# A change to a kernel

A Trainium2 kernel in Tile. Each change is traced through the code before it is run; then its result is given, and at the end why.

## The inputs

From the reference program:

~~~python
D_MODEL = 1024
BATCH = 1
SEQ = 2048
DEPTH = 2
CHUNK = 64
HEAD_DIM = 64
D_MIX = D_MODEL
A_WIDTH = D_MIX // 4
R_WIDTH = 3 * D_MIX // 8
F_WIDTH = 3 * D_MIX // 8
A_GROUPS = A_WIDTH // HEAD_DIM
R_HEADS = R_WIDTH // HEAD_DIM
F_HEADS = F_WIDTH // HEAD_DIM
A_BLOCK = 128
Q_BLOCK = 128
ROPE_THETA = 10000.0
EPS = 1e-6
A_COLS = 3 * A_WIDTH
R_COLS = 4 * R_WIDTH
F_COLS = 4 * F_WIDTH + F_HEADS
D_IN = A_COLS + R_COLS + F_COLS
kernel_name = "hybrid_gmlp_retention_fox_block"
_drawn_inputs = setup_inputs
def setup_inputs(seed: int = 0) -> dict:
    key = jax.random.key(seed)
    ks = jax.random.split(key, 9)
    f32 = jnp.float32
    x = jax.random.normal(ks[0], (BATCH, SEQ, D_MODEL), f32)
    pre_gain = 1.0 + 0.02 * jax.random.normal(ks[1], (DEPTH, D_MODEL), f32)
    post_gain = 1.0 + 0.02 * jax.random.normal(ks[2], (DEPTH, D_MODEL), f32)
    w_in = jax.random.normal(ks[3], (DEPTH, D_MODEL, D_IN), f32) * (D_MODEL ** -0.5)
    b_forget = 3.0 + 0.5 * jax.random.normal(ks[4], (DEPTH, F_HEADS), f32)
    a_norm_gain = 1.0 + 0.02 * jax.random.normal(ks[5], (DEPTH, A_GROUPS, HEAD_DIM), f32)
    a_spatial_w = jax.random.normal(ks[6], (DEPTH, A_GROUPS, A_BLOCK, A_BLOCK), f32) * (A_BLOCK ** -0.5)
    a_spatial_b = 1.0 + 0.02 * jax.random.normal(ks[7], (DEPTH, A_GROUPS, A_BLOCK), f32)
    w_out = jax.random.normal(ks[8], (DEPTH, D_MIX, D_MODEL), f32) * (D_MIX ** -0.5)
    return {"x": x, "pre_gain": pre_gain, "post_gain": post_gain, "w_in": w_in,
            "b_forget": b_forget, "a_norm_gain": a_norm_gain, "a_spatial_w": a_spatial_w,
            "a_spatial_b": a_spatial_b, "w_out": w_out}
def setup_inputs(seed=0):
    import zlib
    import numpy as np
    out = dict(_drawn_inputs(seed))
    spreads = {}
    factors = {}
    for name, (base, spread) in spreads.items():
        noise = np.random.default_rng([zlib.crc32(name.encode()), seed]).standard_normal(out[name].shape)
        drawn = base * np.exp(spread * noise) if base else spread * noise
        out[name] = __import__('jax').numpy.asarray(drawn.astype(out[name].dtype))
    for name, factor in factors.items():
        out[name] = (out[name] * factor).astype(out[name].dtype)
    return out
~~~

## The kernel

This version passes the check below.

~~~python
from contextlib import ExitStack
import numpy as np
import concourse.bass as bass
import concourse.tile as tile
from concourse import mybir
from concourse._compat import with_exitstack
from concourse.masks import make_identity
F32 = mybir.dt.float32
F32R = mybir.dt.float32r
AF = mybir.ActivationFunctionType
ALU = mybir.AluOpType
AX = mybir.AxisListType
PSUM = bass.MemoryType.PSUM
DRAM = bass.MemoryType.DRAM
P = 128
SEQ = 2048
DM = 1024
NT = SEQ // P
KT = DM // P
HD = 64
NSB = 4
EPS = 1e-6
BIG = 1e30
NU = 27
LEAD = 20
PRE = 14
TLEAD = 3
POOL_EVERY = 4
NS = 2
class Background:
    def __init__(self):
        self.active = []
    def add(self, gen):
        try:
            next(gen)
            self.active.append(gen)
        except StopIteration:
            pass
    def tick(self):
        for gen in list(self.active):
            try:
                next(gen)
            except StopIteration:
                self.active.remove(gen)
    def drain(self):
        while self.active:
            self.tick()
def wait(n):
    for _ in range(n):
        yield
@with_exitstack
def trunk(ctx, tc, a, out):
    nc = tc.nc
    mm = nc.tensor.matmul
    depth = a["w_in"].shape[0]
    const = ctx.enter_context(tc.tile_pool(name="const", bufs=1))
    dram = ctx.enter_context(tc.tile_pool(name="dram", bufs=1, space=DRAM))
    ps = ctx.enter_context(tc.tile_pool(name="ps", bufs=1, space=PSUM))
    big = ctx.enter_context(tc.tile_pool(name="big", bufs=4))
    tp = ctx.enter_context(tc.tile_pool(name="tp", bufs=2))
    up = ctx.enter_context(tc.tile_pool(name="up", bufs=NU))
    ctx.enter_context(tc.manual_schedule())
    bg = Background()
    def U(name, dt=F32):
        return up.tile([P, 1024], dt, name=name, tag="u")
    BANKS = {"S": (512, NS), "B": (512, 6 - NS), "D": (512, 2)}
    def bank(name, tag):
        n, bufs = BANKS[tag]
        return ps.tile([P, n], F32, name=name, tag=tag, bufs=bufs)
    def big_tile(name, dt=F32):
        return big.tile([P, KT, 512], dt, name=name, tag="big")
    def small(name, shape, bufs=4):
        return tp.tile(shape, F32, name=name, tag=name, bufs=bufs)
    def heads(ap):
        return ap.rearrange("p (h d) -> p h d", d=HD)
    ident = const.tile([P, P], F32, name="ident")
    make_identity(nc, ident)
    mhalf = const.tile([P, 2], F32, name="mhalf")
    nc.vector.memset(mhalf, -0.5)
    def load_const(name, shape, src):
        t = const.tile(shape, F32, name=name)
        nc.sync.dma_start(out=t, in_=src)
        return t
    def bcast(src, n, tag):
        t = const.tile([P, n], F32, name=tag, tag=tag)
        nc.sync.dma_start(out=t, in_=src.partition_broadcast(P))
        return t
    def load_gain(src):
        t = U("gain")
        nc.sync.dma_start(out=t, in_=src.partition_broadcast(P))
        return t
    def load_x(src):
        x = U("x")
        nc.sync.dma_start(out=x, in_=src)
        return x
    def rstd_of(pieces, junk):
        ss = small("ss", [P, 2])
        rs = small("rs", [P, 1])
        for i, (ap, c) in enumerate(pieces):
            nc.scalar.activation(out=junk[:, c], in_=ap, func=AF.Square, accum_out=ss[:, i:i + 1])
        sm = ss[:, 0:1]
        if len(pieces) == 2:
            nc.gpsimd.tensor_tensor(out=rs, in0=ss[:, 0:1], in1=ss[:, 1:2], op=ALU.add)
            sm = rs
        nc.gpsimd.tensor_scalar(out=rs, in0=sm, scalar1=1.0 / DM, scalar2=EPS, op0=ALU.mult, op1=ALU.add)
        nc.gpsimd.tensor_tensor(out=rs, in0=rs, in1=mhalf[:, 0:1], op=ALU.pow)
        return rs
    def norm(x, gain, hT, t, lag, tag):
        h = U("h")
        rs = rstd_of([(x, slice(0, DM))], h)
        nc.vector.scalar_tensor_tensor(out=h, in0=x, scalar=rs, in1=gain, op0=ALU.mult, op1=ALU.mult)
        yield from wait(lag)
        for g in range(2):
            pt = bank("pt", tag)
            for k in range(4):
                kk = 4 * g + k
                nc.tensor.transpose(pt[:, k * P:(k + 1) * P], h[:, kk * P:(kk + 1) * P], ident)
            nc.scalar.copy(out=hT[t // 4][:, 4 * g:4 * g + 4, (t % 4) * P:(t % 4 + 1) * P],
                           in_=pt.rearrange("p (k c) -> p k c", c=P))
            if g == 0:
                yield
    def split(src, on_pool=False):
        t = U("HL", F32R)
        n = 1
        for d in src.shape[1:]:
            n *= d
        H, L = t[:, 0:n], t[:, 512:512 + n]
        v = (lambda ap: ap) if len(src.shape) == 2 else (lambda ap: ap.rearrange("p (k c) -> p k c", c=src.shape[2]))
        nc.scalar.copy(out=v(H), in_=src)
        eng = nc.gpsimd if on_pool else nc.vector
        eng.tensor_tensor(out=v(L), in0=src, in1=v(H), op=ALU.subtract)
        return H, L
    def weight_gen(pieces, dst, pool=lambda k: True):
        pend = []
        for k in range(KT + 2):
            if k < KT:
                if k % 2 == 0:
                    f2 = U("wf")
                f = f2[:, (k % 2) * 512:(k % 2 + 1) * 512]
                off = 0
                for src, w in pieces:
                    ap = src[k]
                    o_ = f[:, off:off + w]
                    if len(ap.shape) == 3:
                        o_ = o_.rearrange("p (c e) -> p c e", c=ap.shape[1])
                    nc.sync.dma_start(out=o_, in_=ap)
                    off += w
                pend.append(f[:, :off])
            if k > 1:
                dst.append(split(pend[k - 2], on_pool=pool(k)))
            yield
    def in_proj(l, hT, w0, next_norm):
        w_in = a["w_in"][l].rearrange("(k p) e -> k p e", p=P)
        rz = w_in[:, :, 768:2304].rearrange("k p (c e) -> k p c e", c=4)
        az = w_in[:, :, 0:768].rearrange("k p (c e) -> k p c e", c=3)
        chunks = [("v", [(w_in[:, :, 3072:3456], 384), (w_in[:, :, 3840:3846], 6)]),
                  ("g", [(w_in[:, :, 3456:3840], 384)]),
                  ("q", [(w_in[:, :, 2304:2688], 384)]), ("k", [(w_in[:, :, 2688:3072], 384)])]
        chunks += [(("a", m), [(az[:, :, :, m * P:(m + 1) * P], 384)]) for m in range(2)]
        chunks += [(("r", m), [(rz[:, :, :, m * P:(m + 1) * P], 512)]) for m in range(3)]
        W = [w0] + [[] for _ in chunks[1:]]
        qk = [[dram.tile([2, 2, HD, SEQ], F32, name=f"qk{l}{w}{m}") for m in range(3)] for w in range(2)]
        vscr = dram.tile([SEQ, 6, P], F32, name=f"vscr{l}")
        cscr = dram.tile([6, SEQ], F32, name=f"cscr{l}")
        gscr = [dram.tile([512, 384], F32, name=f"gscr{l}{s}") for s in range(NSB)]
        y = [dram.tile([512, DM], F32, name=f"y{l}{s}") for s in range(NSB)]
        lg = const.tile([P, 6, NT], F32, name="lg", tag="lg")
        bf = bcast(a["b_forget"][l], 6, "bf")
        qbds = tp.tile([P, 2, 2, P], F32, name="qbds", tag="qbds", bufs=1)
        nc.gpsimd.memset(qbds, 0.0)
        def qk_post(which, m, b, z):
            zt = U("zHL", F32R)
            zH, zL = zt[:, 0:512], zt[:, 512:1024]
            if which == 0:
                nc.scalar.activation(out=zH, in_=z, func=AF.Copy, scale=-0.125)
                nc.vector.scalar_tensor_tensor(out=zL, in0=z, scalar=-0.125, in1=zH, op0=ALU.mult, op1=ALU.subtract)
            else:
                nc.scalar.copy(out=zH, in_=z)
                nc.vector.tensor_tensor(out=zL, in0=z, in1=zH, op=ALU.subtract)
            for e in range(2):
                for i, zz in enumerate((zH, zL)):
                    nc.sync.dma_start(out=qk[which][m][e, i, :, b * 512:(b + 1) * 512],
                                      in_=zz[e * HD:(e + 1) * HD, :].bitcast(F32))
        def qk_chunks(hs):
            for which in range(2):
                ci = 2 + which
                for b in range(4):
                    nxt = []
                    wg = None
                    for m in range(3):
                        z = bank("z", "D")
                        c = slice(m * P, (m + 1) * P)
                        if m == 0 and b == 3:
                            wg = weight_gen(chunks[ci + 1][1], W[ci + 1], lambda k: k % 3 > 0)
                            next(wg)
                            next(wg)
                        for k in range(KT):
                            wH, wL = W[ci][k]
                            H, L = hs[k]
                            mm(z, lhsT=wH[:, c], rhs=H, start=(k == 0), stop=False)
                            mm(z, lhsT=wH[:, c], rhs=L, start=False, stop=False)
                            mm(z, lhsT=wL[:, c], rhs=H, start=False, stop=(k == KT - 1))
                            if m == 2 and (which, b) != (1, 3):
                                nxt.append(split(hT[(b + 1) % 4][:, k]))
                            elif m == 2 and k == 4:
                                nxt = token_split(0)
                            if wg and (m == 2 or (k % 4 == 3 and len(W[ci + 1]) < 4)):
                                next(wg, None)
                            bg.tick()
                        qk_post(which, m, b, z)
                    hs = nxt
            return hs
        def v_post(t, z):
            vv = tp.tile([P, 6, 2, HD], F32R, name="vv", tag="w3", bufs=3)
            zv = heads(z[:, 0:384])
            nc.scalar.copy(out=vv[:, :, 0], in_=zv)
            nc.vector.tensor_tensor(out=vv[:, :, 1], in0=zv, in1=vv[:, :, 0], op=ALU.subtract)
            nc.vector.tensor_tensor(out=lg[:, :, t], in0=z[:, 384:390], in1=bf, op=ALU.add)
            nc.sync.dma_start(out=vscr[t * P:(t + 1) * P].rearrange("p h d -> p (h d)"),
                              in_=vv.rearrange("p h i d -> p (h i d)").bitcast(F32))
            if t == NT - 1:
                yield from cum_forget()
            yield
        def cum_forget():
            lgf = lg.rearrange("p h t -> p (h t)")
            e1 = tp.tile([P, 96], F32, name="e1", tag="at")
            nc.scalar.activation(out=e1, in_=lgf, func=AF.Abs)
            nc.scalar.activation(out=e1, in_=e1, func=AF.Exp, scale=-1.0)
            nc.scalar.activation(out=e1, in_=e1, func=AF.Ln, bias=1.0)
            nc.vector.scalar_tensor_tensor(out=lgf, in0=lgf, scalar=0.0, in1=e1, op0=ALU.min, op1=ALU.subtract)
            yield from wait(16)
            pt = bank("ct", "B")
            nc.tensor.transpose(pt[:96, :P], lgf, ident)
            lt = tp.tile([96, P], F32, name="lt", tag="at")
            nc.scalar.copy(out=lt, in_=pt[:96, :P])
            cs = tp.tile([96, P], F32, name="cs", tag="kT")
            nc.vector.tensor_tensor_scan(out=cs, data0=lt, data1=lt, initial=0.0, op0=ALU.add, op1=ALU.bypass)
            yield from wait(4)
            pt = bank("ct2", "B")
            mm(pt[:96, 0:1], lhsT=tri, rhs=cs[:, P - 1:P])
            off = small("off", [96, 1], bufs=1)
            nc.scalar.copy(out=off, in_=pt[:96, 0:1])
            nc.vector.tensor_scalar(out=cs, in0=cs, scalar1=off, scalar2=None, op0=ALU.add)
            nc.sync.dma_start(out=cscr.rearrange("h (t p) -> (h t) p", p=P), in_=cs)
        def g_post(t, z):
            th = tp.tile([P, 384], F32, name="th", tag="w3", bufs=3)
            nc.scalar.activation(out=th, in_=z[:, :384], func=AF.Tanh, scale=0.5)
            nc.vector.scalar_tensor_tensor(out=th, in0=th, scalar=1.0, in1=z[:, :384],
                                           op0=ALU.add, op1=ALU.mult)
            nc.sync.dma_start(out=gscr[t // 4][(t % 4) * P:(t % 4 + 1) * P, :], in_=th)
            yield
        state = {}
        def r_post(m, t, z):
            if t == 0:
                state["s"] = tp.tile([P, P], F32, name="sbd", tag="sbd")
                nc.gpsimd.memset(state["s"], 0.0)
            sbd = state["s"]
            zc = z[:, 0:256].rearrange("p (c d) -> p c d", d=32)
            w3 = tp.tile([P, 4, 256], F32, name="w3", tag="w3", bufs=3)
            t1, t2, rot = w3[:, 0], w3[:, 1], w3[:, 2]
            half = lambda ap, i: ap.rearrange("p (c s d) -> p c s d", s=2, d=32)[:, :, i]
            bc = lambda tab, n: tab[:, t].unsqueeze(1).to_broadcast([P, n, 32])
            nc.vector.tensor_tensor(out=t1.rearrange("p (c d) -> p c d", d=32), in0=zc, in1=bc(cos, 8), op=ALU.mult)
            nc.vector.tensor_tensor(out=t2.rearrange("p (c d) -> p c d", d=32), in0=zc, in1=bc(sin, 8), op=ALU.mult)
            nc.gpsimd.tensor_tensor(out=half(rot, 0), in0=half(t1, 0), in1=half(t2, 1), op=ALU.subtract)
            nc.gpsimd.tensor_tensor(out=half(rot, 1), in0=half(t1, 1), in1=half(t2, 0), op=ALU.add)
            v = tp.tile([P, P], F32, name="v", tag="v")
            nc.scalar.copy(out=v, in_=z[:, 256:384])
            th = tp.tile([P, P], F32, name="rth", tag="rth")
            nc.scalar.activation(out=th, in_=z[:, 384:512], func=AF.Tanh, scale=0.5)
            g = tp.tile([P, P], F32, name="rg", tag="rg")
            nc.vector.scalar_tensor_tensor(out=g, in0=th, scalar=1.0, in1=z[:, 384:512], op0=ALU.add, op1=ALU.mult)
            kd = tp.tile([P, P], F32, name="kd", tag="kd")
            nc.gpsimd.tensor_tensor(out=heads(kd), in0=heads(rot[:, 128:256]),
                                    in1=kdec[:, 2 * m:2 * m + 2].unsqueeze(2).to_broadcast([P, 2, HD]), op=ALU.mult)
            yield from wait(4)
            pt = bank("pt", "B")
            nc.tensor.transpose(pt[:, 0:P], rot[:, 0:P], ident)
            nc.tensor.transpose(pt[:, P:2 * P], rot[:, P:2 * P], ident)
            kT = tp.tile([P, P], F32, name="kT", tag="kT")
            nc.scalar.copy(out=kT, in_=pt[:, P:2 * P])
            qbd = qbds[:, t % 2]
            nc.scalar.copy(out=qbd[0:HD, 0], in_=pt[0:HD, 0:P])
            nc.scalar.copy(out=qbd[HD:P, 1], in_=pt[HD:P, 0:P])
            qd = tp.tile([P, P], F32, name="qd", tag="qd")
            nc.vector.tensor_tensor(out=qd, in0=pt[:, 0:P], in1=qdec[:, m], op=ALU.mult)
            yield from wait(2)
            sc = bank("sc", "B")
            mm(sc[:, 0:256], lhsT=kT, rhs=qbd.rearrange("p h i -> p (h i)"))
            kv = sc[:, 256:384]
            if t < NT - 1:
                mm(kv, lhsT=kd, rhs=v)
            at = tp.tile([P, 2, P], F32, name="at", tag="at")
            nc.vector.tensor_tensor(out=at, in0=sc[:, 0:256].rearrange("p (h i) -> p h i", i=P),
                                    in1=dmat[:, 2 * m:2 * m + 2], op=ALU.mult)
            o = bank("o", "B")
            mm(o[:, 0:P], lhsT=qd, rhs=sbd, start=True, stop=False)
            yield from wait(2)
            mm(o[:, 0:HD], lhsT=at[:, 0], rhs=v[:, 0:HD], start=False, stop=False)
            mm(o[:, HD:P], lhsT=at[:, 1], rhs=v[:, HD:P], start=False, stop=True)
            if t < NT - 1:
                for e in range(2):
                    r = slice(e * HD, (e + 1) * HD)
                    nc.vector.scalar_tensor_tensor(out=sbd[r, r], in0=sbd[r, r], scalar=sdec[r, m:m + 1],
                                                   in1=kv[r, r], op0=ALU.mult, op1=ALU.add)
            yield
            mv = small("mv", [P, 2, 2])
            for e in range(2):
                bs = small("bs", [P, 6])
                nc.vector.bn_stats(out=bs, in_=o[:, e * HD:(e + 1) * HD])
                nc.vector.bn_aggr(out=mv[:, e], in_=bs)
            hr = small("hr", [P, 2])
            nc.gpsimd.tensor_scalar(out=hr, in0=mv[:, :, 1], scalar1=4.0, scalar2=4.0 * EPS, op0=ALU.mult, op1=ALU.add)
            nc.gpsimd.tensor_tensor(out=hr, in0=hr, in1=mhalf, op=ALU.pow)
            yield from wait(4)
            yr = tp.tile([P, P], F32, name="yr", tag="yr")
            for e in range(2):
                c = slice(e * HD, (e + 1) * HD)
                nc.vector.tensor_scalar(out=yr[:, c], in0=o[:, c], scalar1=mv[:, e, 0:1], scalar2=hr[:, e:e + 1],
                                        op0=ALU.subtract, op1=ALU.mult)
            nc.gpsimd.tensor_tensor(out=yr, in0=yr, in1=g, op=ALU.mult)
            yield
            nc.sync.dma_start(out=y[t // 4][(t % 4) * P:(t % 4 + 1) * P, 256 + m * P:256 + (m + 1) * P], in_=yr)
        def a_setup():
            ws = U("ws")
            wsT = ws[:, 0:512].rearrange("p (g i) -> p g i", g=4)
            ag = ws[:, 512:768]
            wsl = tp.tile([P, 512], F32, name="wsl", tag="w3", bufs=3)
            nc.sync.dma_start(out=wsl.rearrange("p (g j) -> p g j", g=4), in_=a["a_spatial_w"][l].rearrange("g i j -> i g j"))
            bs2 = const.tile([P, 4], F32, name="bs2", tag="bs2")
            nc.sync.dma_start(out=bs2, in_=a["a_spatial_b"][l].rearrange("g i -> i g"))
            nc.sync.dma_start(out=ag, in_=a["a_norm_gain"][l].rearrange("g d -> (g d)").partition_broadcast(P))
            state["ag"] = ag
            state["ws"] = wsT, bs2
            yield from wait(8)
            pt = bank("pt", "B")
            for gi in range(4):
                c = slice(gi * P, (gi + 1) * P)
                nc.tensor.transpose(pt[:, c], wsl[:, c], ident)
            nc.scalar.activation(out=ws[:, 0:512], in_=pt, func=AF.Copy, scale=0.5)
            for gi in range(4):
                nc.gpsimd.memset(wsT[64:128, gi, 0:64], 0.0)
            nc.gpsimd.tensor_scalar(out=bs2, in0=bs2, scalar1=0.5, scalar2=None, op0=ALU.mult)
        def a_post(m, t, z):
            s, r = divmod(t, 4)
            if r == 0:
                state["vu"] = U("vu")
            vn, ug = (state["vu"][:, i * 512:(i + 1) * 512].rearrange("p (e r d) -> p e r d", e=2, r=4) for i in range(2))
            uv = tp.tile([P, 256], F32, name="uv", tag="at")
            nc.scalar.activation(out=uv, in_=z[:, 0:256], func=AF.Gelu_apprx_tanh)
            th = tp.tile([P, P], F32, name="rth", tag="rth")
            nc.scalar.activation(out=th, in_=z[:, 256:384], func=AF.Tanh, scale=0.5)
            g = tp.tile([P, P], F32, name="rg", tag="rg")
            nc.vector.scalar_tensor_tensor(out=g, in0=th, scalar=1.0, in1=z[:, 256:384], op0=ALU.add, op1=ALU.mult)
            nc.gpsimd.tensor_tensor(out=ug[:, :, r], in0=heads(uv[:, 0:P]), in1=heads(g), op=ALU.mult)
            mv = small("mv", [P, 2, 2])
            for e in range(2):
                bs = small("bs", [P, 6])
                nc.vector.bn_stats(out=bs, in_=uv[:, P + e * HD:P + (e + 1) * HD])
                nc.vector.bn_aggr(out=mv[:, e], in_=bs)
            hr = small("hr", [P, 2])
            nc.gpsimd.tensor_scalar(out=hr, in0=mv[:, :, 1], scalar1=EPS, scalar2=None, op0=ALU.add)
            nc.gpsimd.tensor_tensor(out=hr, in0=hr, in1=mhalf, op=ALU.pow)
            yield from wait(3)
            for e in range(2):
                nc.vector.tensor_scalar(out=vn[:, e, r], in0=uv[:, P + e * HD:P + (e + 1) * HD],
                                        scalar1=mv[:, e, 0:1], scalar2=hr[:, e:e + 1],
                                        op0=ALU.subtract, op1=ALU.mult)
            nc.gpsimd.tensor_tensor(out=vn[:, :, r], in0=vn[:, :, r], in1=heads(state["ag"][:, m * P:(m + 1) * P]), op=ALU.mult)
            if r < 3:
                return
            yield from wait(3)
            wsT, bs2 = state["ws"]
            sc = bank("sc", "B")
            for e in range(2):
                mm(sc[:, e * 256:(e + 1) * 256], lhsT=wsT[:, 2 * m + e], rhs=vn[:, e].rearrange("p r d -> p (r d)"))
            yield
            ya = tp.tile([P, 512], F32, name="ya", tag="w3", bufs=3)
            for e in range(2):
                nc.vector.scalar_tensor_tensor(
                    out=ya.rearrange("p (r e d) -> p r e d", r=4, e=2)[:, :, e],
                    in0=sc[:, e * 256:(e + 1) * 256].rearrange("p (r d) -> p r d", d=HD),
                    scalar=bs2[:, 2 * m + e:2 * m + e + 1], in1=ug[:, e], op0=ALU.add, op1=ALU.mult)
            nc.sync.dma_start(out=y[s][:, m * P:(m + 1) * P].rearrange("(r p) c -> p r c", p=P),
                              in_=ya.rearrange("p (r c) -> p r c", r=4))
        def token_split(t):
            return [split(hT[t // 4][:, 4 * g:4 * g + 4, (t % 4) * P:(t % 4 + 1) * P]) for g in range(2)]
        loads = FoxLoads(l, qk, vscr, cscr)
        fx = None
        cur = token_split(0)
        for ci in (0, 1, 4, 5, 6, 7, 8):
            kind, pieces = chunks[ci]
            n = sum(w for _, w in pieces)
            wg = weight_gen(chunks[ci + 1][1], W[ci + 1]) if ci + 1 < len(chunks) else None
            last = ci == len(chunks) - 1
            if ci == 4:
                cur = qk_chunks(cur)
            if kind == ("a", 0):
                bg.add(a_setup())
            for t in range(NT):
                if wg and t >= 3:
                    next(wg, None)
                nxt = []
                z = bank("z", "D")
                if ci == 0 and next_norm:
                    next_norm(t)
                for k in range(KT):
                    H, L = cur[k // 4]
                    wH, wL = W[ci][k]
                    c = slice((k % 4) * P, (k % 4 + 1) * P)
                    mm(z[:, :n], lhsT=H[:, c], rhs=wH[:, :n], start=(k == 0), stop=False)
                    mm(z[:, :n], lhsT=H[:, c], rhs=wL[:, :n], start=False, stop=False)
                    mm(z[:, :n], lhsT=L[:, c], rhs=wH[:, :n], start=False, stop=(k == KT - 1))
                    if ci == 1 and t == NT - 1:
                        nxt.append(split(hT[0][:, k]))
                    elif k == 0 and not (last and t == NT - 1):
                        nxt = token_split((t + 1) % NT)
                    bg.tick()
                    if fx and k % 2 and fx.chunks < PRE and t >= 10:
                        fx.s_step()
                        fx.e_step()
                cur = nxt
                if kind == "v":
                    bg.add(v_post(t, z))
                elif kind == "g":
                    bg.add(g_post(t, z))
                elif kind[0] == "r":
                    bg.add(r_post(kind[1], t, z))
                else:
                    bg.add(a_post(kind[1], t, z))
                if last:
                    if t == 3:
                        loads.kv(0)
                        loads.issue(2)
                    if t == 7:
                        loads.q(0)
                        loads.c(0)
                        loads.issue(4)
                        fx = Fox(loads, gscr, y)
                    if t == 11:
                        loads.kv(1)
                        loads.issue(2)
        bg.drain()
        return fx, y
    class FoxLoads:
        def __init__(self, l, qk, vscr, cscr):
            self.qk, self.vscr, self.cscr = qk, vscr, cscr
            self.K, self.V, self.Q, self.C = {}, {}, {}, {}
            self.queue = []
        def kv(self, h):
            if h >= 6:
                return
            m, e = divmod(h, 2)
            t = big_tile("kv", F32R)
            K = t[:, 0:4].rearrange("p c n -> p (c n)")
            V = t[:, 4:8].rearrange("p c (b d) -> p (c b) d", d=P)
            self.queue.append((K, self.qk[1][m][e].rearrange("i d t -> (i d) t")))
            self.queue.append((V, self.vscr[:, h].rearrange("(t p) d -> p t d", p=P)))
            self.K[h], self.V[h] = K, V
        def q(self, h):
            if h >= 6:
                return
            m, e = divmod(h, 2)
            t = big_tile("q", F32R)
            Q = [t[:, 4 * i:4 * i + 4].rearrange("p c n -> p (c n)") for i in range(2)]
            for i in range(2):
                for d in range(2):
                    self.queue.append((Q[i][d * HD:(d + 1) * HD], self.qk[0][m][e, i]))
            self.Q[h] = Q
        def issue(self, n=1):
            for _ in range(min(n, len(self.queue))):
                o, i = self.queue.pop(0)
                nc.gpsimd.dma_start(out=o, in_=i)
        def c(self, h):
            if h >= 6:
                return
            self.C[h] = []
            for b in range(2):
                t = U("cbc")
                nc.sync.dma_start(out=t, in_=self.cscr[h, b * 1024:(b + 1) * 1024].partition_broadcast(P))
                self.C[h].append(t)
    class Fox:
        def __init__(self, loads, gscr, y):
            self.ld, self.gscr, self.y = loads, gscr, y
            self.S = [(h, s, r, c) for h in range(6) for s in range(NSB) for r in range(4) for c in range(s + 1)]
            self.V = [(h, s, j) for h in range(6) for s in range(NSB) for j in range(4 * s + 4)]
            self.si = 0
            self.chunks = 0
            self.cols = 0
            self.vcols = 0
            self.vi = 0
            self.ti = 0
            self.rows = {}
            self.exps = []
            self.den = {}
            self.rd = {}
            self.T = {}
            self.o2 = {}
            self.low = None
            self.cbds = {}
            self.diag = [(h, s, r) for h in range(6) for s in range(NSB) for r in range(4)]
        def cbd_step(self):
            if not self.diag:
                return
            h, s, r = self.diag.pop(0)
            n = (r + 1) * P
            cbd = tp.tile([P, 512], F32, name="cbd", tag="w3", bufs=3)
            nc.gpsimd.affine_select(out=cbd[:, :n], in_=self.ld.C[h][s // 2][:, (s % 2) * 512:(s % 2) * 512 + n],
                                    pattern=[[-1, n]], compare_op=ALU.is_ge, fill=BIG, base=r * P, channel_multiplier=1)
            self.cbds[h, s, r] = cbd
        def s_step(self):
            if self.si >= len(self.S):
                return
            h, s, r, c = self.S[self.si]
            self.si += 1
            self.chunks += 1
            self.cols += 512 if c < s else (r + 1) * P
            if h > 0 and (s, r, c) == (0, 2, 0):
                self.ld.q(h + 1)
            K, Q = self.ld.K[h], self.ld.Q[h]
            n = 512 if c < s else (r + 1) * P
            qc = slice((4 * s + r) * P, (4 * s + r + 1) * P)
            if c == 0:
                if r == 0:
                    self.den[h, s] = small("den", [P, 4, 2], bufs=6)
                self.prev = 3e38
                if (h, s, r) not in self.cbds:
                    self.cbd_step()
            S = bank("S", "S")
            kc = slice(c * 512, c * 512 + n)
            mm(S[:, :n], lhsT=Q[0][:, qc], rhs=K[:, kc], start=True, stop=False)
            mm(S[:, :n], lhsT=Q[1][:, qc], rhs=K[:, kc], start=False, stop=True)
            if c % 2 == 0 and c < s:
                self.tile = U("row")
                row = self.tile[:, 0:512]
            elif c % 2:
                row = self.tile[:, 512:1024]
            elif r % 2 == 0:
                self.shared = U("row")
                row = self.shared[:, 0:512]
            else:
                row = self.shared[:, 512:1024]
            cb = self.cbds.pop((h, s, r)) if c == s else self.ld.C[h][c // 2][:, (c % 2) * 512:(c % 2 + 1) * 512]
            mn = small("mn", [P, 1], bufs=12)
            nc.vector.tensor_tensor_reduce(out=row[:, :n], in0=S[:, :n], in1=cb[:, :n],
                                           scale=1.0, scalar=self.prev, op0=ALU.add, op1=ALU.min, accum_out=mn)
            self.prev = mn
            self.rows[h, s, r, c] = row
            if c % 2:
                self.exps.append([self.tile[:, :512 + n], None, self.den[h, s][:, r, c // 2:c // 2 + 1]])
            elif c == s:
                self.exps.append([row[:, :n], None, self.den[h, s][:, r, c // 2:c // 2 + 1]])
            if c == s:
                for e in self.exps:
                    e[1] = e[1] or mn
                self.cbd_step()
        def e_step(self):
            if self.exps and self.exps[0][1] is not None:
                row, mn, den = self.exps.pop(0)
                nc.scalar.activation(out=row, in_=row, func=AF.Exp, scale=-1.0, bias=mn, accum_out=den)
        def t_step(self):
            if self.ti >= len(self.V):
                return
            h, s, j = self.V[self.ti]
            r0 = max(0, j - 4 * s)
            c0 = r0 * P
            T = bank("T", "B")
            for r in range(r0, 4):
                nc.tensor.transpose(T[:, r * P:(r + 1) * P], self.rows[h, s, r, j // 4][:, (j % 4) * P:(j % 4 + 1) * P], ident)
            t = U("PHL", F32R)
            PH, PL = t[:, 0:512], t[:, 512:1024]
            if POOL_EVERY and self.ti % POOL_EVERY == POOL_EVERY - 1:
                Ts = U("Ts")
                nc.scalar.copy(out=Ts[:, c0:512], in_=T[:, c0:])
                nc.gpsimd.tensor_scalar(out=PH[:, c0:], in0=Ts[:, c0:512], scalar1=1.0, scalar2=0.0, op0=ALU.mult, op1=ALU.add)
                nc.gpsimd.tensor_tensor(out=PL[:, c0:], in0=Ts[:, c0:512], in1=PH[:, c0:], op=ALU.subtract)
                self.T[self.ti] = PH, PL
                self.ti += 1
                return
            nc.scalar.copy(out=PH[:, c0:], in_=T[:, c0:])
            self.low = lambda: nc.vector.tensor_tensor(out=PL[:, c0:], in0=T[:, c0:], in1=PH[:, c0:], op=ALU.subtract)
            self.T[self.ti] = PH, PL
            self.ti += 1
        def l_step(self):
            if self.low:
                self.low()
            self.low = None
        def v_step(self):
            h, s, j = self.V[self.vi]
            m, e = divmod(h, 2)
            PH, PL = self.T.pop(self.vi)
            c0 = max(0, j - 4 * s) * P
            if j == 0:
                self.acc = bank("acc", "D")
            V = self.ld.V[h]
            mm(self.acc[:, c0:], lhsT=V[:, j], rhs=PH[:, c0:], start=(j == 0), stop=False)
            mm(self.acc[:, c0:], lhsT=V[:, j], rhs=PL[:, c0:], start=False, stop=(j == 4 * s + 3))
            self.vi += 1
            if j == 4 * s + 3:
                bg.add(self.finish(h, s, self.acc))
        def finish(self, h, s, acc):
            m, e = divmod(h, 2)
            if e == 0 and s % 2 == 0:
                self.o2[s // 2] = U("o2")
            o2 = self.o2[s // 2][:, (s % 2) * 512:(s % 2 + 1) * 512]
            yield
            lo = tp.tile([HD, 512], F32, name="lo", tag="w3", bufs=3)
            nc.scalar.copy(out=lo, in_=acc[HD:P, :])
            nc.vector.tensor_tensor(out=o2[e * HD:(e + 1) * HD], in0=acc[0:HD, :], in1=lo, op=ALU.add)
            if e == 0:
                self.rd[s] = small("rd", [P, 2, 4], bufs=6)
            rd = self.rd[s]
            den = self.den.pop((h, s))
            nc.vector.tensor_reduce(out=rd[:, e], in_=den[:, :, 0:s // 2 + 1], op=ALU.add, axis=AX.X)
            if e == 0:
                return
            nc.gpsimd.tensor_scalar(out=rd, in0=rd, scalar1=2.0, scalar2=None, op0=ALU.mult)
            gy = U("gy")
            g, yf = gy[:, 0:512], gy[:, 512:1024]
            nc.sync.dma_start(out=g.rearrange("p (r c) -> p r c", c=P),
                              in_=self.gscr[s][:, m * P:(m + 1) * P].rearrange("(r p) c -> p r c", p=P))
            yield
            yield
            yield
            nc.vector.reciprocal(out=rd, in_=rd)
            T = bank("oT", "B")
            for r in range(4):
                nc.tensor.transpose(T[:, r * P:(r + 1) * P], o2[:, r * P:(r + 1) * P], ident)
            yield
            q4 = lambda ap: ap.rearrange("p (r e d) -> p r e d", e=2, d=HD)
            nc.vector.tensor_tensor(out=q4(yf), in0=q4(T), in1=rd.rearrange("p e r -> p r e").unsqueeze(3).to_broadcast([P, 4, 2, HD]),
                                    op=ALU.mult)
            nc.gpsimd.tensor_tensor(out=yf, in0=yf, in1=g, op=ALU.mult)
            yield
            nc.sync.dma_start(out=self.y[s][:, 640 + m * P:640 + (m + 1) * P].rearrange("(r p) c -> p r c", p=P),
                              in_=yf.rearrange("p (r c) -> p r c", c=P))
    def fox(fx):
        ld = fx.ld
        while fx.exps and fx.exps[0][1] is not None:
            fx.e_step()
        ld.q(1)
        ld.issue(4)
        ld.c(1)
        for _ in range(TLEAD):
            fx.l_step()
            fx.t_step()
        for i, (h, s, j) in enumerate(fx.V):
            fx.e_step()
            if len(fx.exps) > 3:
                fx.e_step()
            fx.l_step()
            n = 0
            while n < 2 and fx.si < len(fx.S) and fx.cols < fx.vcols + LEAD * 512:
                fx.s_step()
                n += 1
            fx.vcols += 512 - max(0, j - 4 * s) * P
            fx.t_step()
            fx.v_step()
            ld.issue()
            bg.tick()
            if s == 0 and j == 3 and h > 0:
                ld.kv(h + 1)
                ld.c(h + 1)
            yield i
    def out_weights(l, dst):
        w = a["w_out"][l].rearrange("(k p) e -> k p e", p=P)
        pend = []
        for k in range(2 * KT + 2):
            if k < 2 * KT:
                if k % 2 == 0:
                    f = U("wf")
                    nc.sync.dma_start(out=f, in_=w[k // 2])
                pend.append(f[:, (k % 2) * 512:(k % 2 + 1) * 512])
            if k > 1:
                dst.append(split(pend[k - 2], on_pool=k % 3 > 0))
            yield
    def out_proj(l, y, W, x_src, x_dst, hT, next_w):
        post = load_gain(a["post_gain"][l])
        pre = load_gain(a["pre_gain"][l + 1]) if hT is not None else None
        def load_y(t):
            yt = U("y")
            nc.sync.dma_start(out=yt, in_=y[t // 4][(t % 4) * P:(t % 4 + 1) * P, :])
            return yt
        def y_T(ys, g):
            T = bank("yT", "B")
            for k in range(4):
                kk = 4 * g + k
                nc.tensor.transpose(T[:, k * P:(k + 1) * P], ys[:, kk * P:(kk + 1) * P], ident)
            return split(T)
        def o_post(t, wide):
            x = load_x(x_src(t))
            o = U("o")
            rs = rstd_of(wide, o)
            yield
            for ap, c in wide:
                nc.vector.scalar_tensor_tensor(out=o[:, c], in0=ap, scalar=rs, in1=post[:, c], op0=ALU.mult, op1=ALU.mult)
            nc.vector.tensor_tensor(out=o, in0=o, in1=x, op=ALU.add)
            nc.sync.dma_start(out=x_dst(t), in_=o)
            if hT is not None:
                yield
                yield from norm(o, pre, hT, t, 8, "B")
        ys = load_y(0)
        yield
        nys = load_y(1)
        cur = []
        for g in range(2):
            cur.append(y_T(ys, g))
            yield
        ys = nys
        yield
        wg = None
        for t in range(NT):
            oo = [bank("oo", "DS"[t % 2]) for _ in range(2)]
            wide = [(oo[g], slice(g * 512, (g + 1) * 512)) for g in range(2)]
            nxt = []
            if t == NT - 1 and next_w:
                wg = weight_gen(*next_w, lambda k: k % 3 > 0)
                next(wg)
                next(wg)
            for k in range(KT):
                H, L = cur[k // 4]
                c = slice((k % 4) * P, (k % 4 + 1) * P)
                w = W[2 * k], W[2 * k + 1]
                for x, i, first, last in ((H, 0, True, False), (H, 1, False, False), (L, 0, False, True)):
                    for g in range(2):
                        mm(oo[g], lhsT=x[:, c], rhs=w[g][i], start=(k == 0 and first), stop=(k == KT - 1 and last))
                if t + 1 < NT and k in (3, 4):
                    nxt.append(y_T(ys, k - 3))
                    if k == 4 and t + 2 < NT:
                        ys = load_y(t + 2)
                if wg:
                    next(wg, None)
                bg.tick()
            cur = nxt
            bg.add(o_post(t, wide))
    x_src = lambda t: a["x"][t * P:(t + 1) * P, :]
    pg = load_gain(a["pre_gain"][0])
    hT = [big_tile(f"hT{b}") for b in range(4)]
    W0 = []
    first_w = lambda l: [(a["w_in"][l].rearrange("(k p) e -> k p e", p=P)[:, :, 3072:3456], 384),
                         (a["w_in"][l].rearrange("(k p) e -> k p e", p=P)[:, :, 3840:3846], 6)]
    xq = {}
    def next_norm(t):
        if t + 4 < NT:
            xq[t + 4] = load_x(x_src(t + 4))
        if t + 3 < NT:
            bg.add(norm(xq.pop(t + 3), pg, hT, t + 3, 10, "B"))
    for t in range(4):
        xq[t] = load_x(x_src(t))
    gens = [norm(xq.pop(t), pg, hT, t, 1, "B") for t in range(3)]
    wg = weight_gen(first_w(0), W0, lambda k: k % 3 > 0)
    for g in gens:
        next(g)
        next(wg)
    for g in gens:
        for i in range(3):
            next(g, None)
            next(wg, None)
    for _ in wg:
        pass
    cos = load_const("cos", [P, NT, 32], a["cos"].rearrange("(t p) d -> p t d", p=P))
    sin = load_const("sin", [P, NT, 32], a["sin"].rearrange("(t p) d -> p t d", p=P))
    dmat = load_const("dmat", [P, 6, P], a["dmat"].rearrange("h j i -> j h i"))
    qdec = load_const("qdec", [P, 3, P], a["qdec"].rearrange("m p i -> p m i"))
    kdec = load_const("kdec", [P, 6], a["kdec"])
    sdec = load_const("sdec", [P, 3], a["sdec"])
    tri = load_const("tri", [96, 96], a["tri"])
    for l in range(depth):
        fx, y = in_proj(l, hT, W0, next_norm if l == 0 else None)
        W = []
        og = out_weights(l, W)
        for i in fox(fx):
            if i >= len(fx.V) - 22:
                next(og, None)
            if l == depth - 1 and i == len(fx.V) - 4:
                op = out_proj(l, y, W, x_src, lambda t: out[t * P:(t + 1) * P, :], None, None)
            elif i == len(fx.V) - 4:
                x1 = [dram.tile([P, DM], F32, name=f"x{l}{t}") for t in range(NT)]
                hT = [big_tile(f"hT{b}") for b in range(4)]
                W0 = []
                nw = first_w(l + 1)
                op = out_proj(l, y, W, x_src, lambda t, x1=x1: x1[t], hT, (nw, W0))
                x_src = lambda t, x1=x1: x1[t]
            if i >= len(fx.V) - 4:
                next(op)
        for _ in og:
            pass
        for _ in op:
            pass
        if l == depth - 1:
            bg.drain()
def tables():
    f = np.float32
    half = 32
    inv = f(10000.0) ** (-np.arange(half, dtype=f) / f(half))
    ang = np.arange(SEQ, dtype=f)[:, None] * inv[None, :]
    lg = np.log(1.0 - np.exp2(-5.0 - np.arange(6)))
    i = np.arange(P)
    allowed = (i[:, None] // 64) <= (i[None, :] // 64)
    dmat = np.exp(lg[:, None, None] * np.abs(i[:, None] - i[None, :])) * allowed * 0.125
    qd = np.exp(lg[:, None] * (i + 1.0)) * 0.125
    qdec = np.repeat(qd[:, None, :], HD, axis=1).reshape(3, P, P)
    kdec = np.exp(lg[None, :] * (P - 1.0 - i)[:, None])
    sdec = np.repeat(np.exp(lg * P).reshape(3, 2).T, HD, axis=0)
    c = np.arange(96)
    tri = (c[:, None] // NT == c[None, :] // NT) & (c[:, None] < c[None, :])
    t = dict(cos=np.cos(ang), sin=np.sin(ang), dmat=dmat, qdec=qdec, kdec=kdec, sdec=sdec, tri=tri)
    return {k: np.ascontiguousarray(v, dtype=f) for k, v in t.items()}
def kernel(**inputs):
    import concourse.bacc as bacc
    from concourse.bass_utils import run_bass_kernel_spmd
    arrays = {k: np.ascontiguousarray(v) for k, v in inputs.items()}
    b, s, d = arrays["x"].shape
    arrays["x"] = arrays["x"].reshape(s, d)
    arrays.update(tables())
    nc = bacc.Bacc("TRN2", target_bir_lowering=False, num_devices=1)
    a = {k: nc.dram_tensor(k, v.shape, mybir.dt.from_np(v.dtype), kind="ExternalInput").ap()
         for k, v in arrays.items()}
    out = nc.dram_tensor("out", (s, d), F32, kind="ExternalOutput").ap()
    with tile.TileContext(nc) as tc:
        trunk(tc, a, out)
    r = run_bass_kernel_spmd(nc, [arrays], core_ids=[0])
    return np.asarray(r.results[0]["out"]).reshape(b, s, d)
~~~

## The check

Each version is built for the chip and then run in the instruction-level simulator with its race detector on. The run must end, and the outputs must be finite and agree with the reference within bounds. A version can fail by a data race, a semaphore race, a deadlock, NaN or inf, wrong values, a read of memory that it has not written, or a refusal by the build. The simulator fills memory that was never written with NaN and refuses most reads of bytes that still belong to an earlier tile. Tile gives a tile its slot at its first write; tiles of one tag take their slots in the order in which the code first writes them, while other ready work may be reordered; a deadlock over slots is found when the kernel is built.

## Change 1, to the kernel above

~~~diff
--- before.py
+++ after.py
@@ -434,10 +434,11 @@
                         loads.issue(2)
                     if t == 7:
                         loads.q(0)
+                        loads.q(1)
                         loads.c(0)
                         loads.issue(4)
                         fx = Fox(loads, gscr, y)
-                    if t == 11:
+                    if t == 8:
                         loads.kv(1)
                         loads.issue(2)
         bg.drain()
@@ -457,16 +458,15 @@
             self.queue.append((K, self.qk[1][m][e].rearrange("i d t -> (i d) t")))
             self.queue.append((V, self.vscr[:, h].rearrange("(t p) d -> p t d", p=P)))
             self.K[h], self.V[h] = K, V
-        def q(self, h):
-            if h >= 6:
+        def q(self, u):
+            if u >= 6 * NSB:
                 return
+            h, s = divmod(u, NSB)
             m, e = divmod(h, 2)
-            t = big_tile("q", F32R)
-            Q = [t[:, 4 * i:4 * i + 4].rearrange("p c n -> p (c n)") for i in range(2)]
-            for i in range(2):
-                for d in range(2):
-                    self.queue.append((Q[i][d * HD:(d + 1) * HD], self.qk[0][m][e, i]))
-            self.Q[h] = Q
+            t = U("q", F32R).rearrange("p (i n) -> p i n", i=2)
+            for d in range(2):
+                self.queue.append((t[d * HD:(d + 1) * HD], self.qk[0][m][e, :, :, s * 512:(s + 1) * 512].rearrange("i d n -> d i n")))
+            self.Q[u] = t[:, 0], t[:, 1]
         def issue(self, n=1):
             for _ in range(min(n, len(self.queue))):
                 o, i = self.queue.pop(0)
@@ -515,11 +515,13 @@
             self.si += 1
             self.chunks += 1
             self.cols += 512 if c < s else (r + 1) * P
-            if h > 0 and (s, r, c) == (0, 2, 0):
-                self.ld.q(h + 1)
-            K, Q = self.ld.K[h], self.ld.Q[h]
+            if (r, c) == (0, 0):
+                self.ld.q(4 * h + s + 2)
+                if s == 3:
+                    self.wide = [big_tile("rows") for _ in range(2)]
+            K, Q = self.ld.K[h], self.ld.Q[4 * h + s]
             n = 512 if c < s else (r + 1) * P
-            qc = slice((4 * s + r) * P, (4 * s + r + 1) * P)
+            qc = slice(r * P, (r + 1) * P)
             if c == 0:
                 if r == 0:
                     self.den[h, s] = small("den", [P, 4, 2], bufs=6)
@@ -531,7 +533,10 @@
             mm(S[:, :n], lhsT=Q[0][:, qc], rhs=K[:, kc], start=True, stop=False)
             mm(S[:, :n], lhsT=Q[1][:, qc], rhs=K[:, kc], start=False, stop=True)
             if c % 2 == 0 and c < s:
-                self.tile = U("row")
+                if s == 3:
+                    self.tile = self.wide[r // 2][:, 4 * (r % 2) + c:4 * (r % 2) + c + 2].rearrange("p a n -> p (a n)")
+                else:
+                    self.tile = U("row")
                 row = self.tile[:, 0:512]
             elif c % 2:
                 row = self.tile[:, 512:1024]
@@ -638,9 +643,6 @@
         ld = fx.ld
         while fx.exps and fx.exps[0][1] is not None:
             fx.e_step()
-        ld.q(1)
-        ld.issue(4)
-        ld.c(1)
         for _ in range(TLEAD):
             fx.l_step()
             fx.t_step()
@@ -660,6 +662,7 @@
             bg.tick()
             if s == 0 and j == 3 and h > 0:
                 ld.kv(h + 1)
+            if s == 1 and j == 3:
                 ld.c(h + 1)
             yield i
     def out_weights(l, dst):
~~~

### Trace

**Step 1. The diff, hunk by hunk.**
- `in_proj`, t == 7: `loads.q(1)` is added before `loads.c(0)` and `loads.issue(4)`. The index of `q` changes meaning in the next hunk.
- `in_proj`: `loads.kv(1)` and `loads.issue(2)` move from t == 11 to t == 8.
- `FoxLoads.q`: the argument becomes a unit `u = 4h + s`. The tile moves from tag "big" (4 slots) to tag "u" (27 slots), holds 512 query columns, and queues two DMAs instead of four.
- `s_step`: it calls `q(4 * h + s + 2)` at every `(r, c) == (0, 0)`. At s == 3 it takes two "big" tiles as `self.wide`. `qc` becomes local to the unit.
- `s_step`: for s == 3 the row pair c, c+1 lives in `self.wide`.
- `fox`: `ld.q(1)`, `ld.issue(4)`, `ld.c(1)` are removed from the head.
- `fox`: `ld.c(h + 1)` moves to s == 1, j == 3, for every h.

**Step 2. Shape and indices of the new Q tile.** `U("q", F32R).rearrange("p (i n) -> p i n", i=2)` is [128, 2, 512]. The destination slice `t[d * HD:(d + 1) * HD]` is [64, 2, 512]. The source `qk[0][m][e, :, :, s*512:(s+1)*512]` is [2, 64, 512], rearranged to [64, 2, 512]. These agree. The old layout put the H part in `Q[0]` and the L part in `Q[1]`, each duplicated on both partition halves; the new one gives `t[:, 0]` and `t[:, 1]` the same content. Partitions come from dim 0 alone, as the Trainium skill's SBUF page asks. The transfer goes from F32 DRAM to an F32R tile; the skill's DMA page makes a float32r destination a cast, which belongs to the GpSimd queue, and `issue` uses `nc.gpsimd.dma_start`. With `qc = slice(r * P, (r + 1) * P)`, r = 3 ends at 512. Legal and in range.

**Step 3. The queue count in `in_proj`.** The question is whether every queued DMA is issued before its reader. `issue` pops from the front; nothing else pops.
- t == 3: `kv(0)` appends 2, `issue(2)` pops 2. Queue 0.
- t == 7: `q(0)` appends 2, `q(1)` appends 2, `issue(4)` pops 4. Queue 0. `Fox` is built.
- t == 8: `kv(1)` appends 2, `issue(2)` pops 2. Queue 0.
- t from 9 to 15: no further `issue` in the printed loop. The next ones are in `fox`, one per iteration, after `in_proj` has returned.

So units 0 and 1 are loaded, and any unit from 2 on depends on an `issue` in `fox`.

**Step 4. How far the prefetch runs inside `in_proj`.** The guard is `if fx and k % 2 and fx.chunks < PRE and t >= 10`, with `PRE = 14`. Each t offers k = 1, 3, 5, 7, four steps. The order of `self.S` for h = 0 is s = 0: 4 entries (indices 0 to 3); s = 1: 4 rows of 2 chunks, 8 entries (4 to 11); s = 2 starts at index 12.
- t = 10: indices 0 to 3, unit 0. At index 0 `self.ld.q(2)` appends two DMAs; queue 2.
- t = 11: indices 4 to 7, unit 1. At index 4 `q(3)` appends two; queue 4.
- t = 12: indices 8 to 11, unit 1.
- t = 13: `chunks` is 12, below 14, so index 12 is (0, 2, 0, 0), and then index 13 is (0, 2, 0, 1).

At index 12 the code first calls `q(4)`, making the queue 6, and then reads `self.ld.Q[4 * h + s]`, which is `Q[2]`.

**Step 5. Who has written `Q[2]` at that point.** `self.Q[2]` was assigned in `q(2)`, so the Python lookup succeeds. Its only writers are the two queue entries `t[0:64]` and `t[64:128]`. By step 3 neither has been handed to `nc.gpsimd.dma_start`. Then `mm(S[:, :n], lhsT=Q[0][:, qc], rhs=K[:, kc], ...)` is emitted with lhsT from a tile with no write before it. In the old code one `Q` tile covered all 2048 queries of head 0 and was issued at t == 7, so index 12 there read loaded columns; the new unit granularity breaks that.

Could dependency tracking repair it? A read traced before the write yields at best a write-after-read order, so the later DMA follows the matmul. Could the prefetch stop earlier? It stops at `chunks == 14`, and two of its steps, indices 12 and 13, use unit 2. Could `bg.tick()` issue the loads? The background generators printed (`r_post`, `finish`, `norm` and the others) never call `issue`. The read of an unwritten tile therefore stands on every schedule. A tile gets its slot only at its first write, so this read also has no slot of its own.

**Step 6. Later units.** In `fox`, the first iteration runs up to two `s_step` calls before its `ld.issue()`, again on unit 2 (indices 14, 15), with the queue still at 6. Thus more matmuls read unloaded `Q[2]`. Unit 3 starts at index 24, about iteration 5, after about five issues, so its two DMAs are out by then. Only unit 2 is hit.

**Step 7. `c(1)` moved.** At h = 0, s = 1, j = 3 `vcols` is 1280 + 2048 = 3328, so S columns reach about 3328 + 10240 = 13568. Head 0 has 1280 + 3328 + 5376 + 7424 = 17408 columns. The first use of `C[1]` is the `cbd_step` at the end of row (0, 3, 3), at 17408. It is defined in time.

**Step 8. "big" slots.** The four hT slots go to kv(0), kv(1) and the first `wide` pair. kv(1) is written at t == 8, when `hT[1]` was last split at t = 6; the `wide` pair waits on hT[2] and hT[3], which end by t = 14. For h = 1, `wide` is written once columns reach 17408 + 9984 = 27392, that is when vcols exceeds 17152, at j = 15 of (0, 3). The transposes run `TLEAD = 3` ahead, so the last one reading the old pair was already traced. No cycle appears. The wide index `4 * (r % 2) + c` with c in {0, 2} gives at most 6:8, inside KT = 8.

**Step 9. Pool "u".** Query tiles add a few live slots of 27, while s == 3 rows release some. The exact peak is not formed here.

**Step 10. Weighing.** The certain fault is the matmul at index 12, at t = 13 of the last chunk in layer 0, whose `Q[2]` DMAs sit unissued in the queue. The forecast is a refused read of memory not yet written; a deadlock over a tile without a slot, or NaN, is the less likely form of the same fault.

Verdict before the run: it reads memory that it has not written, or goes out of bounds (chance of passing: 3 in 100).

### Result

The version read memory that it had not written, or went out of bounds.

~~~text
RuntimeError: Attempt to read data for sbuf tensor q_7929 (id: 1324) accessed memory that's potentially conflicting with
  - HL_7831 (line 65, id: 1303)
~~~

## Trying a fix

Steps 3 to 5 found it: `q_7929` is likely `Q[2]`, read at index 12 while its two DMAs wait in the queue, and the bytes still belong to `HL_7831`. A repair can issue them after `q(2)` and before t == 13; the loop in `in_proj` does so.

~~~diff
--- before.py
+++ after.py
@@ -442,4 +442,6 @@
                         loads.kv(1)
                         loads.issue(2)
+                    if t == 11:
+                        loads.issue(4)
         bg.drain()
         return fx, y
~~~

By the end of t == 11 the queue holds two DMAs each for units 2 and 3, so `issue(4)` writes both before index 12. Only unit 4's two entries then enter `fox`. At that point tag "u" holds about 23 of 27 tiles: 8 weights, 4 splits, 6 rows, 2 of C, 3 of Q. The main risk is the later peak, counted near 25, and an overlooked holder could still deadlock it. Chance of passing: 80 in 100.

The patched version passed the check.

The run confirms that issuing the queued loads at t == 11 removes the refused read, and that the pools give no deadlock; the patched version was not run on a chip. The patch cures the fault and keeps the whole change. Its fixed place depends on `PRE` and `t >= 10`; by the same count an `issue` beside `fx.s_step()` would also put unit 2's writes before index 12. At t == 11 "6 rows" is four, hence 21 tiles; the sixth comes with index 10, where row (0, 1, 3) takes its tile at c = 0.

## Why change 1 failed

The deciding rule is in the check's text: a tile gets its slot at its first write, and most reads of bytes that still belong to an earlier tile are refused. So a tile's write must be traced before its read, and `self.queue.append` is no write; the write exists once `issue` reaches `nc.gpsimd.dma_start`.

Before the change, the one Q tile of head 0 held all 2048 queries and was issued at t == 7, ahead of every prefetch step.

A chip would multiply leftover bytes as queries, since the loads come later in the program; by the code this is harm, though not run there.

The trace in hindsight. The forecast before the first run was right, and steps 3 to 5 decided it.

Recounted: heads of 40 entries, columns 1280 + 3328 + 5376 + 7424 = 17408, the 13568 bound, 27392 against vcols 17152, and the five issues before index 24 all hold.

Step 9 left the peak of pool "u" open, and step 8's slot argument for "big" covered only some tiles; the patched version's pass settles both for the build and the simulator. The message names a q tile without its unit; by the counts of steps 4 to 6 unit 2 is the only one read before its loads are issued, and the pass after they were issued earlier agrees with it.

To carry over. When a whole load is cut into units fed through a software queue, count the `issue` calls against the appends up to each unit's first read, including in any prefetch loop that runs before the regular issuing loop starts.
